# Seven-product feed-forward path: forming and splitting the four input block sums on the vector engine, with matching changes to buffer overlays, semaphore counts and modulation-fetch scheduling

A Trainium2 kernel in raw Bass, reviewed for correctness before it was run.

## The reference

~~~python
import jax, jax.numpy as jnp
from jax import lax
import numpy as np
D_MODEL = 1024
BATCH = 1
SEQ = 512
DEPTH = 2
HEAD_DIM = 64
A_HEADS = 8
A_KV_HEADS = 2
B_HEADS = 8
B_KV_HEADS = 2
IDX_HEADS = 8
IDX_DIM = 64
WINDOW = 128
BLOCK = 128
TOPK_MAX = 256
ROPE_THETA = 10000.0
D_FF = ((-(-8 * D_MODEL // 3)) + 255) // 256 * 256
ALPHA = (2.0 * DEPTH) ** 0.25
BETA = (8.0 * DEPTH) ** -0.25
A_Q = A_HEADS * HEAD_DIM
A_KV = A_KV_HEADS * HEAD_DIM
B_Q = B_HEADS * HEAD_DIM
B_KV = B_KV_HEADS * HEAD_DIM
I_Q = IDX_HEADS * IDX_DIM
I_K = IDX_DIM
I_W = IDX_HEADS
_PIECES = [A_Q, A_KV, A_KV, B_Q, B_KV, B_KV, I_Q, I_K]
SPLITS = [int(v) for v in np.cumsum(_PIECES)]
D_IN = SPLITS[-1] + I_W
kernel_name = "hybrid_swa_sink_dsa_deepnorm_adaln"
def layer_norm(x, g, b, eps=1e-5):
    xf = x.astype(jnp.float32)
    mu = jnp.mean(xf, -1, keepdims=True)
    var = jnp.mean(jnp.square(xf - mu), -1, keepdims=True)
    return ((xf - mu) * lax.rsqrt(var + eps) * g.astype(jnp.float32) + b.astype(jnp.float32)).astype(x.dtype)
def rms_norm(x, g, eps=1e-6):
    xf = x.astype(jnp.float32)
    ms = jnp.mean(jnp.square(xf), -1, keepdims=True)
    return (xf * lax.rsqrt(ms + eps) * g.astype(jnp.float32)).astype(x.dtype)
def rope(x, pos):
    half = x.shape[-1] // 2
    inv = ROPE_THETA ** (-jnp.arange(half, dtype=jnp.float32) / half)
    ang = pos.astype(jnp.float32)[..., None] * inv
    cos = jnp.cos(ang)[:, :, None, :]
    sin = jnp.sin(ang)[:, :, None, :]
    xf = x.astype(jnp.float32)
    x1, x2 = xf[..., :half], xf[..., half:]
    return jnp.concatenate([x1 * cos - x2 * sin, x2 * cos + x1 * sin], -1).astype(x.dtype)
def swa_with_sinks(q, k, v, sinks):
    B, S, H, D = q.shape
    KVH = k.shape[2]
    G = H // KVH
    nb = S // BLOCK
    qb = q.reshape(B, nb, BLOCK, KVH, G, D)
    kb = k.reshape(B, nb, BLOCK, KVH, D)
    vb = v.reshape(B, nb, BLOCK, KVH, D)
    pad = jnp.zeros_like(kb[:, :1])
    kk = jnp.concatenate([jnp.concatenate([pad, kb[:, :-1]], 1), kb], axis=2)
    vv = jnp.concatenate([jnp.concatenate([pad, vb[:, :-1]], 1), vb], axis=2)
    s = jnp.einsum('bnqhgd,bnkhd->bnhgqk', qb, kk).astype(jnp.float32) * (D ** -0.5)
    qi = jnp.arange(BLOCK)[:, None]
    kj = jnp.arange(2 * BLOCK)[None, :]
    delta = BLOCK + qi - kj
    band = (delta >= 0) & (delta < WINDOW)
    has_prev = (jnp.arange(nb) > 0)[:, None, None] | (kj >= BLOCK)[None]
    mask = band[None] & has_prev
    s = jnp.where(mask[None, :, None, None], s, -jnp.inf)
    sink = jnp.broadcast_to(sinks.astype(jnp.float32).reshape(1, 1, KVH, G, 1, 1), s.shape[:-1] + (1,))
    p = jax.nn.softmax(jnp.concatenate([s, sink], -1), axis=-1)[..., :-1].astype(v.dtype)
    o = jnp.einsum('bnhgqk,bnkhd->bnqhgd', p, vv)
    return o.reshape(B, S, H * D)
def dsa_sparse_attention(q, k, v, qi, ki, wi):
    B, S, H, D = q.shape
    KVH = k.shape[2]
    G = H // KVH
    nb = S // BLOCK
    topk = min(TOPK_MAX, S // 4)
    w_scaled = wi.astype(jnp.float32) * (IDX_HEADS ** -0.5 * IDX_DIM ** -0.5)
    bidx = jnp.arange(B)[:, None, None]
    key_pos = jnp.arange(S)
    def to_blocks(a):
        return a.reshape((B, nb, BLOCK) + a.shape[2:]).swapaxes(0, 1)
    def one_block(args):
        qb, qib, wb, n = args
        t = n * BLOCK + jnp.arange(BLOCK)
        rel = jax.nn.relu(jnp.einsum('bqhd,bsd->bqhs', qib, ki).astype(jnp.float32))
        score = jnp.einsum('bqhs,bqh->bqs', rel, wb)
        causal = key_pos[None, :] <= t[:, None]
        score = jnp.where(causal[None], score, -jnp.inf)
        _, sel = lax.top_k(score, topk)
        ks = k[bidx, sel]
        vs = v[bidx, sel]
        qg = qb.reshape(B, BLOCK, KVH, G, D)
        s = jnp.einsum('bqhgd,bqnhd->bqhgn', qg, ks).astype(jnp.float32) * (D ** -0.5)
        valid = (sel <= t[None, :, None])[:, :, None, None, :]
        s = jnp.where(valid, s, -jnp.inf)
        p = jax.nn.softmax(s, axis=-1).astype(v.dtype)
        o = jnp.einsum('bqhgn,bqnhd->bqhgd', p, vs)
        return o.reshape(B, BLOCK, H * D)
    out = lax.map(one_block, (to_blocks(q), to_blocks(qi), to_blocks(w_scaled), jnp.arange(nb)))
    return out.swapaxes(0, 1).reshape(B, S, H * D)
def hybrid_mixer(h, pos, w_in, sinks, g_a, g_b, w_o):
    B, S, _ = h.shape
    proj = h @ w_in
    qa, ka, va, qb, kb, vb, qi, ki, wi = jnp.split(proj, SPLITS, axis=-1)
    def heads(a, n):
        return a.reshape(B, S, n, -1)
    qa = rope(heads(qa, A_HEADS), pos)
    ka = rope(heads(ka, A_KV_HEADS), pos)
    va = heads(va, A_KV_HEADS)
    qb = rope(heads(qb, B_HEADS), pos)
    kb = rope(heads(kb, B_KV_HEADS), pos)
    vb = heads(vb, B_KV_HEADS)
    qi = rope(heads(qi, IDX_HEADS), pos)
    ki = rope(ki[:, :, None, :], pos)[:, :, 0, :]
    ya = swa_with_sinks(qa, ka, va, sinks)
    yb = dsa_sparse_attention(qb, kb, vb, qi, ki, wi)
    y = jnp.concatenate([rms_norm(ya, g_a), rms_norm(yb, g_b)], -1)
    return y @ w_o
def swiglu(h, w_gate, w_up, w_down):
    return (jax.nn.silu(h @ w_gate) * (h @ w_up)) @ w_down
def setup_inputs(seed: int = 0) -> dict:
    key = jax.random.key(seed)
    ks = jax.random.split(key, 20)
    f32 = jnp.float32
    nrm = lambda k, shape, s: jax.random.normal(k, shape, f32) * s
    x = nrm(ks[0], (BATCH, SEQ, D_MODEL), 1.0)
    c = nrm(ks[1], (BATCH, D_MODEL), 1.0)
    offset = jax.random.randint(ks[2], (BATCH, 1), 0, 1024, dtype=jnp.int32)
    positions = offset + jnp.arange(SEQ, dtype=jnp.int32)[None, :]
    w_ada = nrm(ks[3], (DEPTH, D_MODEL, 6 * D_MODEL), 0.5 * D_MODEL ** -0.5)
    b_ada = nrm(ks[4], (DEPTH, 6 * D_MODEL), 0.01)
    col_scale = np.ones((D_IN,), np.float32)
    col_scale[SPLITS[1]:SPLITS[2]] = BETA
    col_scale[SPLITS[4]:SPLITS[5]] = BETA
    w_in = nrm(ks[5], (DEPTH, D_MODEL, D_IN), D_MODEL ** -0.5) * jnp.asarray(col_scale)
    attn_sinks = nrm(ks[6], (DEPTH, A_HEADS), 1.0)
    g_a = 1.0 + nrm(ks[7], (DEPTH, A_Q), 0.02)
    g_b = 1.0 + nrm(ks[8], (DEPTH, B_Q), 0.02)
    w_o = nrm(ks[9], (DEPTH, A_Q + B_Q, D_MODEL), BETA * (A_Q + B_Q) ** -0.5)
    ln1_g = 1.0 + nrm(ks[10], (DEPTH, D_MODEL), 0.02)
    ln1_b = nrm(ks[11], (DEPTH, D_MODEL), 0.02)
    w_gate = nrm(ks[12], (DEPTH, D_MODEL, D_FF), D_MODEL ** -0.5)
    w_up = nrm(ks[13], (DEPTH, D_MODEL, D_FF), D_MODEL ** -0.5)
    w_down = nrm(ks[14], (DEPTH, D_FF, D_MODEL), BETA * D_FF ** -0.5)
    ln2_g = 1.0 + nrm(ks[15], (DEPTH, D_MODEL), 0.02)
    ln2_b = nrm(ks[16], (DEPTH, D_MODEL), 0.02)
    return {"x": x, "c": c, "positions": positions, "w_ada": w_ada, "b_ada": b_ada,
            "w_in": w_in, "attn_sinks": attn_sinks, "g_a": g_a, "g_b": g_b, "w_o": w_o,
            "ln1_g": ln1_g, "ln1_b": ln1_b, "w_gate": w_gate, "w_up": w_up, "w_down": w_down,
            "ln2_g": ln2_g, "ln2_b": ln2_b}
def reference(x, c, positions, w_ada, b_ada, w_in, attn_sinks, g_a, g_b, w_o,
              ln1_g, ln1_b, w_gate, w_up, w_down, ln2_g, ln2_b):
    c_act = jax.nn.silu(c)
    for l in range(DEPTH):
        mod = (c_act @ w_ada[l] + b_ada[l])[:, None, :]
        sh1, sc1, gt1, sh2, sc2, gt2 = jnp.split(mod, 6, axis=-1)
        h = x * (1.0 + sc1) + sh1
        y = hybrid_mixer(h, positions, w_in[l], attn_sinks[l], g_a[l], g_b[l], w_o[l])
        x = layer_norm(ALPHA * x + (1.0 + gt1) * y, ln1_g[l], ln1_b[l])
        h = x * (1.0 + sc2) + sh2
        y = swiglu(h, w_gate[l], w_up[l], w_down[l])
        x = layer_norm(ALPHA * x + (1.0 + gt2) * y, ln2_g[l], ln2_b[l])
    return x
_drawn_inputs = setup_inputs
def setup_inputs(seed=0):
    import zlib
    import numpy as np
    out = dict(_drawn_inputs(seed))
    spreads = {}
    factors = {'attn_sinks': 4.013, 'g_a': 6.032, 'g_b': 5.72}
    for name, (base, spread) in spreads.items():
        noise = np.random.default_rng([zlib.crc32(name.encode()), seed]).standard_normal(out[name].shape)
        drawn = base * np.exp(spread * noise) if base else spread * noise
        out[name] = __import__('jax').numpy.asarray(drawn.astype(out[name].dtype))
    for name, factor in factors.items():
        out[name] = (out[name] * factor).astype(out[name].dtype)
    return out
~~~

## The kernel before

This version passed the check below.

Parts that the change does not touch are left out, as marked.

~~~python
from contextlib import ExitStack
import numpy as np
import concourse.bass as bass
from concourse import mybir
F32 = mybir.dt.float32
F32R = mybir.dt.float32r
I32 = mybir.dt.int32
ALU = mybir.AluOpType
ACT = mybir.ActivationFunctionType
P = 128
D_MODEL, SEQ, DEPTH = 1024, 512, 2
HD = 64
HEADS = 8
KV_HEADS = 2
PAIRS = HEADS // KV_HEADS
TOPK = min(256, SEQ // 4)
D_FF = ((-(-8 * D_MODEL // 3)) + 255) // 256 * 256
ALPHA = (2.0 * DEPTH) ** 0.25
LN_EPS, RMS_EPS = 1e-5, 1e-6
ROPE_THETA = 10000.0
T = SEQ // P
KD = D_MODEL // P
HALF = D_MODEL // 2
FC = D_FF // P
FG = (12, FC - 12)
PW = 1024
CW = (512, 328, 512, 256, 512)
CK = (2, 2, 2, 4, 2)
CP = tuple(KD // k for k in CK)
C0P = tuple(sum(CP[:c]) for c in range(5))
WO_P = sum(CP)
GU_P = (WO_P + 8, WO_P + 8 + 2 * FG[0] + FG[0])
DN_P = (GU_P[0] + 2 * FG[0], GU_P[1] + 2 * FG[1])
NP = DN_P[1] + FG[1]
RING = 4
assert NP % RING == 0 and NP == 92 and D_MODEL == 1024 and SEQ == 512
PHASES = [(C0P[c], CP[c]) for c in range(5)] + [(WO_P, 4), (WO_P + 4, 4)]
# ... lines 38 to 40 left out
BANKS = {0: 0, 1: 4, 2: 0, 3: 0, WO0: 0, WO1: 4, DN00: 0, DN01: 4, DN10: 4, DN11: 0}
GU_BANK = (4, 0)
SEVEN = (1,)
SEVEN_F = FG[1]
UNIT_ROWS = HALF
COLS = SEQ // 2
A_BANK, C_BANK, E_BANK, GU_TEMP = (0, 1), 2, (4, 3), (6, 7)
def own_units():
    units = [("G1", 0), ("X", 0)]
    for f in range(SEVEN_F):
        units += [("S4", f - 1)] if f > 0 else []
        units += [("X", f + 1)] if f + 1 < SEVEN_F else []
    return units + [("S4", SEVEN_F - 1)]
OWN_UNITS = own_units()
SUMS = ("S2", "S4")
UNITS = [("A", t) for t in range(T)] + [("B", 0), ("B", 1), ("B", 3), ("B", 2)]
IDX_TILES = (3, 2, 1)
WO0_ORDER = (0, 3, 1, 2)
SC_AT = (None, 0, 256, 640)
SC_W = 1152
P_RING = 4
QB_BANK = 5
QB_FREE = 40
REDUCE_AT = 36
PAIRS_FROM = 48
PT_RING = 4
DVE_HEADS = (3, 7)
LAG_T, LAG_V = 3, 5
LAG_NORM, LAG_ROOT, LAG_SCALE, LAG_Y, LAG_SPLIT = 6, 7, 8, 11, 12
QB_FRONT = 3
QB_STEPS = (None,) * QB_FRONT + (1,) + tuple(4 + 5 * n // 2 for n in range((T - 1) * CP[4]))
ROPE_AT = tuple(QB_STEPS[CP[4] * t + CP[4] - 1] + 2 for t in range(T))
QB_AT = (9, 21, 30, 45)
ASIDE = range(2 * KD + 4, 3 * KD)
WO_AT = (42, 47, 52, 57)
GATE_AT = 63
GAIN_AT = (39, 44, 49, 54, 58, 60, 62, 64)
AFFINE_AT = (4, 8, 18, 28)
EARLY_ROUNDS = 2
INDEX_ROUNDS = 3
ROUNDS_AT = {1: [5 * n // 2 for n in range(TOPK // 8 - EARLY_ROUNDS)],
             2: [8, 12, 16, 19, 24, 26, 29] + [39, 41, 43, 46, 48, 50, 52],
             3: [1 + 13 * n // 4 for n in range(TOPK // 8 - EARLY_ROUNDS - INDEX_ROUNDS)]}
ROUND_TILES = {i: [t for t in IDX_TILES if i in ROUNDS_AT[t]] for i in range(64)}
MASKS_AT = {36: (1,), 41: (3,), 54: (2,)}
SH1, SC1, SH2, SC2, GT1, GT2 = range(6)
ADA_ORDER = ((0, SH1), (0, SC1), (0, SH2), (0, GT1), (0, SC2), (1, SH1), (1, SC1), (1, SH2), (1, SC2),
             (0, GT2), (1, GT1), (1, GT2))
ADA_COLUMNS = 8
SUM_FIRST = ((1, 3, 5, 7), (8, 9, 10))
VECTOR_FIRST = ((0, 2, 4, 6), (11, 12, 13, 14, 15))
MOD_WIDE = (P, 64)
TAKEN = -3.3e38
CUT = -3.1e38
NEG = -1.0e38
# ... lines 96 to 99 left out
def build_trunk(nc, x, c_col, positions, inv_freq, weights, w_ada, b_ada, b_gate, ln_col, ln_row, sinks, g_col, out):
    with ExitStack() as ctx:
        def sb(name, shape, dt=F32, on=ctx):
            return on.enter_context(nc.sbuf_tensor(name, shape, dt))
        def sem(name):
            return ctx.enter_context(nc.semaphore(name))
        bank = [ctx.enter_context(nc.psum_tensor(f"bank{i}", [P, 512], F32)) for i in range(8)]
        w_raw = sb("w_raw", [P, RING, PW])
        w_hi = sb("w_hi", [P, RING, PW], F32R)
        w_lo = sb("w_lo", [P, RING, PW], F32R)
        xs = sb("xs", [P, T, D_MODEL])
        with ExitStack() as behind:
            hT_hi_raw = sb("hT_hi_raw", [P, KD, SEQ], on=behind)
            hT_lo_raw = sb("hT_lo_raw", [P, KD, SEQ], on=behind)
            t4_lo = sb("t4_lo", [P, KD // 2, COLS], F32R, on=behind)
            sb("ada_slots", [P, RING - 1, PW], on=behind)
            t4_hi = sb("t4_hi", [P, KD // 2, COLS], F32R, on=behind)
            t2_hi = sb("t2_hi", [P, KD // 2, COLS], F32R, on=behind)
            sb("second_acc_and_gate", [P, 2, PW], on=behind)
            t1_hi = sb("t1_hi", [P, KD // 2, COLS], F32R, on=behind)
            t1_lo = sb("t1_lo", [P, KD // 2, COLS], F32R, on=behind)
        hT_hi = sb("hT_hi", [P, KD, SEQ], F32R)
        hT_lo = sb("hT_lo", [P, KD, SEQ], F32R)
        scratch = sb("scratch", [P, PW])
        ada_w = sb("ada_w", [P, RING, PW])
        ada_acc = sb("ada_acc", [P, 2, PW])
        gt_row = sb("gt_row", [P, D_MODEL])
        g_row = sb("g_row", [P, D_MODEL])
# ... lines 128 to 455 left out
        def _(pool):
            fetched = [2 * KD]
            def ada_fetch(upto):
                while fetched[0] < upto:
                    n = fetched[0]
                    if n in ASIDE:
                        fetched[0] += 1
                        continue
                    pool.wait_ge(ada_used, ring_place(n) - RING + 1)
                    if n < 2 * KD + RING:
                        pool.wait_ge(mod_reduced, 2)
# ... lines 467 to 473 left out
            def rope(l, c, t):
                pool.wait_ge(proj_evac, at_evac(l, c, t))
                if c == 0 and t == 0:
                    pool.wait_ge(h_lo, at_tile(2 * l, T - 1))
                if at_roped(l, c, t) > 1:
                    pool.wait_ge(roped, at_roped(l, c, t) - 1)
                rotate(nc.gpsimd, c, t).then_inc(rotated, 1)
                pool.wait_ge(rotated, at_roped(l, c, t))
                rotate_sum(nc.gpsimd, c, t).then_inc(roped, 1)
            def rope_keys(l, t):
                pool.wait_ge(proj_evac, at_evac(l, 3, t))
                pool.wait_ge(keys_roped, at_roped(l, 3, t) - 1)
                rotate(nc.gpsimd, 3, t).then_inc(keys_rotated, 1)
                pool.wait_ge(keys_rotated, T * l + t + 1)
                rotate_sum(nc.gpsimd, 3, t).then_inc(keys_roped, 1)
            def gain(l, j):
                p = l * NP + WO_P + j
# ... lines 491 to 494 left out
            def gained_low_half(l, j):
# ... lines 496 to 498 left out
                nc.gpsimd.tensor_tensor(w_lo[:, p % RING, :], w_raw[:, p % RING, :],
                                        w_hi[:, p % RING, :].bitcast(F32), ALU.subtract).then_inc(lo_ready, 1)
            def affine(stage, t):
                pool.wait_ge(row_in, 32 * stage)
                pool.wait_ge(x_transposed, at_tile(stage, t))
                for half in range(2):
                    cols = slice(half * HALF, (half + 1) * HALF)
# ... lines 506 to 508 left out
                for half in range(2):
                    cols = slice(half * HALF, (half + 1) * HALF)
                    m = nc.gpsimd.tensor_tensor(xs[:, t, cols], xs[:, t, cols], b_row[:, cols], ALU.add)
                m.then_inc(affine_done, 1)
            def ln_rows(stage):
                if stage > 1:
                    pool.wait_ge(affine_done, at_tile(stage - 2, T - 1))
                pool.dma_start(g_row[:], ln_row[stage - 1, 0:1, :].to_broadcast([P, D_MODEL])).then_inc(row_in, 16)
                pool.dma_start(b_row[:], ln_row[stage - 1, 1:2, :].to_broadcast([P, D_MODEL])).then_inc(row_in, 16)
            t_steps = [0]
            def t_op(out, a, b, op):
                t_steps[0] += 1
                nc.gpsimd.tensor_tensor(out, a, b, op).then_inc(t_step, 1)
                pool.wait_ge(t_step, t_steps[0])
            def input_sums(l):
                def hi(block):
                    return hT_hi[(slice(None),) + block].bitcast(F32)
                def lo(block):
                    return hT_lo[(slice(None),) + block].bitcast(F32)
                pool.wait_ge(piece_used, used(l, DN_P[0] - 1))
                pool.wait_ge(affine_done, at_tile(2 * l, T - 1))
                def own(x, block):
                    return x[(slice(None),) + block]
                t_op(t1_a, hi(b12), hi(b11), ALU.subtract)
                t_op(t1_b, lo(b12), lo(b11), ALU.subtract)
                t_op(t1_b, t1_a, t1_b, ALU.add)
                t_op(t2_b, hi(b22), t1_b, ALU.subtract)
                nc.gpsimd.tensor_tensor(t2_b, t2_b, lo(b22), ALU.add).then_inc(t_raw, 2)
                pool.wait_ge(t_raw, 4 * lap7(l) + 2)
                if l == 0:
                    ada_fetch(6 * DEPTH * KD - KD)
                pool.wait_ge(gt_taken, 2 * l + 2)
                t_op(t4_b, hi(b21), t2_b, ALU.subtract)
                nc.gpsimd.tensor_tensor(t4_b, t4_b, lo(b21), ALU.add).then_inc(t_raw, 1)
                t_op(own(hT_lo_raw, b12), lo(b22), lo(b12), ALU.subtract)
                t_op(own(hT_hi_raw, b12), hi(b22), hi(b12), ALU.subtract)
                nc.gpsimd.tensor_tensor(own(hT_lo_raw, b12), own(hT_hi_raw, b12), own(hT_lo_raw, b12), ALU.add)\
                    .then_inc(t_raw, 1)
            def weight_sums(l):
                for f in range(SEVEN_F):
                    gate = w_raw[:, slot(l, gate_piece(f)), :]
                    if f == 0:
                        pool.wait_ge(unit_lo, at_own(l, "G1", 0))
                    else:
                        pool.wait_ge(lo_ready, converted(l, up_piece(f - 1)))
                    pool.wait_ge(x_summed, 2 * at_f(l, f))
                    nc.gpsimd.tensor_tensor(gate[:, 0:HALF], x_row[:, HALF:PW], gate[:, 0:HALF], ALU.subtract)\
# ... lines 556 to 561 left out
                pool.wait_ge(p5_done, at_f(l, SEVEN_F - 1))
            nc.gpsimd.memset(minus_half[:], -0.5).then_inc(pool_step, 1)
            nc.gpsimd.memset(ident[:], 0.0).then_inc(pool_step, 1)
            nc.gpsimd.memset(band[:], 0.0).then_inc(pool_step, 1)
            nc.gpsimd.memset(ones[:], 1.0).then_inc(consts, 1)
            pool.wait_ge(pool_step, 3)
            nc.gpsimd.affine_select(out=ident[:], in_=ident[:], compare_op=ALU.not_equal, fill=1.0, base=0,
# ... lines 569 to 583 left out
            for l in range(DEPTH):
                if l == 0:
                    ada_fetch(2 * KD + RING)
                    pool.wait_ge(h_hi, at_tile(0, T - 1))
                    for i, n in enumerate(ASIDE):
                        pool.dma_start(aside[i], w_ada[n // KD, n % KD]).then_inc(aside_in[i], 16)
                    ada_fetch(3 * KD + 2)
                    for i in range(1, 4):
                        pool.wait_ge(aside_scaled, i + 1)
                        if i > 1:
                            pool.wait_ge(aside_summed, i - 1)
                        nc.gpsimd.tensor_tensor(aside[0], aside[0], aside[i], ALU.add).then_inc(aside_summed, 1)
                        if i == 2:
                            ada_fetch(3 * KD + RING)
# ... lines 598 to 605 left out
                for g in range(KV_HEADS):
                    other = slice((1 - g) * HD, (2 - g) * HD)
                    nc.gpsimd.memset(kT[other, :, g, :], 0.0).then_inc(keys_zeroed, 1)
                    pool.wait_ge(keys_zeroed, 2 * l + g + 1)
                if l == 0:
                    pool.wait_ge(small_in, 16 * 4)
                if l == 0:
                    ada_fetch(4 * KD + RING)
                    pool.wait_ge(ada_used, ASIDE[0])
                    nc.gpsimd.tensor_tensor(ada_acc[:, 0, :], ada_acc[:, 0, :], aside[0], ALU.add)\
                        .then_inc(aside_summed, 1)
# ... lines 617 to 633 left out
                    if i in WO_AT:
                        gained_low_half(l, WO_AT.index(i))
                if l == 0:
                    ada_fetch(5 * KD + RING)
                ln_rows(2 * l + 1)
                for t in range(T):
                    rsqrt(l, 8 + t)
                if l == 0:
                    base = 5 * KD + RING
                    turns = FG[0] // 2 - int(0 in SEVEN)
                    with pool.Fori(0, turns) as i:
                        for j in range(KD):
                            pool.wait_ge(ada_used, i * KD + (ring_place(base + j) - RING + 1))
                            pool.dma_start(ada_w[:, j % RING, :], w_ada[i + (base + j) // KD, (base + j) % KD])\
                                .then_inc(ada_in[j % RING], 16)
                    fetched[0] = base + KD * turns
                    if l not in SEVEN:
                        ada_fetch(6 * DEPTH * KD)
                if l in SEVEN:
                    input_sums(l)
                    if l == 0:
                        pool.wait_ge(ada_used, ring_place(6 * DEPTH * KD - KD))
                    weight_sums(l)
                    if l == 0:
                        pool.wait_ge(unit_lo, at_own(l, "S4", SEVEN_F - 1))
                        pool.wait_ge(p4_done, at_f(l, SEVEN_F - 1))
                        ada_fetch(6 * DEPTH * KD)
                ln_rows(2 * l + 2)
                for t in range(T if l + 1 < DEPTH else T - 1):
                    rsqrt(l, 12 + t)
        @block.tensor
        def _(pe):
            nc.tensor.sem_inc(piece_used, RING)
            def wait_piece(l, p):
                pe.wait_ge(hi_ready, converted(l, p))
                pe.wait_ge(lo_ready, converted(l, p))
            def split_product(dst, a_hi, a_lo, b_hi, b_lo, first, last):
                pe.matmul(dst, a_hi, b_hi, start=first, stop=False)
                pe.matmul(dst, a_hi, b_lo, start=False, stop=False)
                return pe.matmul(dst, a_lo, b_hi, start=False, stop=last)
            def transpose_x(stage, t, b0):
# ... lines 675 to 677 left out
                else:
                    pe.wait_ge(xhat_ready, at_tile(stage - 1, t))
                if t >= 2:
                    pe.wait_ge(h_scaled_dve, scaled_dve(stage, t - 2))
                    pe.wait_ge(h_scaled_act, at_tile(stage, t - 2))
                for k in range(KD):
                    m = pe.transpose(bank[b0 + 2 * (t % 2) + k // 4][:, (k % 4) * P:(k % 4 + 1) * P],
                                     xs[:, t, k * P:(k + 1) * P], ident[:])
                m.then_inc(x_transposed, 1)
            def reduce_mod(g, b):
                pe.wait_ge(ada_used, ring_place((g + 1) * KD))
                if g == 2:
                    pe.wait_ge(aside_summed, 4)
# ... lines 691 to 709 left out
            def spread_gate(l, which, b):
                g = ADA_ORDER.index((l, (GT1, GT2)[which]))
                pe.wait_ge(ada_used, ring_place((g + 1) * KD))
                for half in range(2):
                    m = pe.matmul(bank[b + half][:], ones[:], ada_acc[:, acc_of(g), half * 512:(half + 1) * 512],
                                  start=True, stop=True)
                m.then_inc(gt_spread, 1)
            def fresh_piece(dst, l, p, a_hi, a_lo, rows, k0, nk, width, first, last):
                s = slot(l, p)
                pe.wait_ge(hi_ready, converted(l, p))
# ... lines 720 to 1003 left out
            def out_first(l, t):
# ... lines 1005 to 1011 left out
                for j in range(n):
# ... lines 1013 to 1020 left out
                    if t == WO0_ORDER[-1]:
                        m.then_inc(piece_used, 1)
                if t != WO0_ORDER[-1]:
                    m.then_inc(tile_done, 1)
# ... lines 1025 to 1051 left out
            def gate_up_seven(l):
                parts = {"G1": (hT_hi, hT_lo, b11), "G2": (hT_hi, hT_lo, b21), "S4": (hT_hi, hT_lo, b22),
                         "S3": (hT_hi, hT_lo, b12)}
                rows = {"S1": (t1_hi, t1_lo), "S2": (t2_hi, t2_lo), "U2": (t4_hi, t4_lo)}
                def product(dst, kind, f, first, last):
                    if kind in rows:
                        m_hi, m_lo = rows[kind]
# ... lines 1059 to 1090 left out
                        pe.wait_ge(gu1_ready, at_f(l, f - 2))
                    product(a_sum(f), "G1", f, True, True).then_inc(p1_done, 1)
                def p6(f):
                    if f == 0:
                        pe.wait_ge(t_lo_ready, 4 * lap7(l) + 2)
                    pe.wait_ge(c_seeded, at_f(l, f))
                    product(a_sum(f), "S2", f, False, True).then_inc(p6_done, 1)
                def p7(f):
                    if f == 0:
                        pe.wait_ge(t_lo_ready, 4 * lap7(l) + 3)
                    pe.wait_ge(p16_taken, at_f(l, f))
                    product(a_sum(f), "S3", f, False, True).then_inc(p7_done, 1)
                def p4(f):
                    if f == 0:
                        pe.wait_ge(t_lo_ready, 4 * lap7(l) + 4)
                    pe.wait_ge(p167_taken, at_f(l, f))
                    product(a_sum(f), "U2", f, False, True).then_inc(p4_done, 1)
                def p2(f):
                    pe.wait_ge(c_seeded, at_f(l, f))
                    product(c_sum, "G2", f, False, True).then_inc(p2_done, 1)
                def p5(f):
                    if f == 0:
                        pe.wait_ge(t_lo_ready, 4 * lap7(l) + 1)
                        pe.wait_ge(z_done, at_z(l, DN01, 0))
                    if f >= 2:
                        pe.wait_ge(gate2_summed, at_f(l, f - 2))
                    product(e_sum(f), "S1", f, True, True).then_inc(p5_done, 1)
                def p3(f):
# ... lines 1119 to 1122 left out
                    else:
                        m.then_inc(piece_used, 3)
                pe.wait_ge(z_done, at_z(l, DN00, T - 1))
                for part in (p1, p5, p6, p2, p7):
# ... lines 1127 to 1140 left out
            def gate_up(l, g):
                s0 = slot(l, GU_P[g])
                b0 = GU_BANK[g]
                def first_product(j, half):
                    cols = slice(half * 256, (half + 1) * 256)
                    dst = bank[b0 + j][:, cols]
                    s = (s0 + j) % RING
                    def product_of(w_part, h_part, first=False, last=False):
                        for k in range(KD):
                            m = pe.matmul(dst, w_part[:, s, k * P:(k + 1) * P], h_part[:, k, cols],
# ... lines 1151 to 1156 left out
                    if j == 0:
                        pe.wait_ge(h_hi, at_tile(2 * l + 1, 2 * half + 1))
                    product_of(w_hi, hT_hi, first=True)
                    if j == 0:
                        pe.wait_ge(lo_ready, converted(l, GU_P[g]))
                        product_of(w_lo, hT_hi)
                        pe.wait_ge(h_lo, at_tile(2 * l + 1, 2 * half + 1))
                        return product_of(w_hi, hT_lo, last=True)
                    product_of(w_hi, hT_lo)
# ... lines 1166 to 1178 left out
                def reduce_ada(i):
                    pe.wait_ge(ada_used, i * KD + ring_place(5 * KD))
                    for k in range(KD):
                        m = pe.transpose(bank[2 + k // 4][:, k % 4 * P:(k % 4 + 1) * P],
                                         ada_acc[:, 1, k * P:(k + 1) * P], ident[:])
                    m.then_inc(mod_reduced, 1)
                if g == 0:
                    for half in range(2):
                        for j in range(4):
                            m = first_product(j, half)
                            if half == 1:
                                m.then_inc(piece_used, 1)
                            elif j == 1:
                                transpose_x(2 * l + 1, T - 1, 0)
# ... lines 1193 to 1304 left out
        def _(act):
# ... lines 1306 to 1381 left out
            def relu(l, i, h):
                act.wait_ge(idx_scored, 24 * l + 8 * i + h + 1)
                part = index_bank(h)[:, 0:(IDX_TILES[i] + 1) * P]
                nc.scalar.activation(part, part, ACT.Relu).then_inc(relu_done, 1)
            def exponential(l, u, h):
                lo, hi = keys_of(UNITS[u])
# ... lines 1388 to 1438 left out
            def feed(l, g):
# ... lines 1440 to 1442 left out
                with act.Fori(0, FG[g] // 2) as i:
                    for f in range(2):
                        act.wait_ge(piece_used, i * 4 + used(l, p0 + 2 * f))
                        nc.scalar.activation(silu_g[:, f, :], bank[GU_BANK[g] + 2 * f][:], ACT.Silu)\
                            .then_inc(gate_read, 1)
                        for j in (2 * f + 4, 2 * f + 5):
                            s = (s0 + j) % RING
                            act.wait_ge(raw_in[s], i * 16 + 16 * ((l * NP + p0 + j) // RING + 1))
                            act.wait_ge(piece_used, i * 4 + (l * NP + p0 + j + 1))
                            nc.scalar.activation(w_hi[:, s, :], w_raw[:, s, :], ACT.Copy).then_inc(hi_ready, 1)
                        act.wait_ge(gu_ready, i * 2 + (f0 + f + 1 + 2))
                        nc.scalar.activation(gu_hi[:, bass.ds(i * 2 + f, 1), :], gu[:, f:f + 1, :], ACT.Copy)\
                            .then_inc(gu_hi_ready, 1)
                conv[0] += 4 * (FG[g] // 2)
            def split_input(l, n):
                hi, raw = ((t1_hi[:], t1_b), (t2_hi[:], t2_b), (t4_hi[:], t4_b),
                           (hT_hi[(slice(None),) + b12], hT_lo_raw[(slice(None),) + b12]))[n]
                act.wait_ge(t_raw, 4 * lap7(l) + (2, 2, 3, 4)[n])
                if n == 1:
                    act.wait_ge(gt_spread, 2 * l + 2)
                elif n == 2 and l == 0:
                    act.wait_ge(ada_used, ring_place(6 * DEPTH * KD - KD))
                nc.scalar.activation(hi, raw, ACT.Copy).then_inc(t_hi_ready, 1)
            def feed_seven(l):
                def entry(f, s):
                    if f == 0:
                        act.wait_ge(piece_used, used(l, GU_P[1] - RING + s))
                def first_unit():
                    raw_ready(act, l, gate_piece(0))
                    entry(0, 0)
                    nc.scalar.activation(unit_in(w_hi, "G1", 0), w_raw[:, slot(l, gate_piece(0)), 0:HALF], ACT.Copy)\
# ... lines 1474 to 1482 left out
                def z_unit(f):
                    act.wait_ge(weights_summed, at_sum(l, "S2", f))
                    entry(f, 1)
                    if f > 0:
                        act.wait_ge(p6_done, at_f(l, f - 1))
                        act.wait_ge(p2_done, at_f(l, f - 1))
                    nc.scalar.activation(both_in(w_hi, "S2", f), w_raw[:, slot(l, gate_piece(f)), :], ACT.Copy)\
# ... lines 1490 to 1516 left out
                def take_p16(f):
                    act.wait_ge(p6_done, at_f(l, f))
                    if f >= 2:
                        act.wait_ge(gate2_summed, at_f(l, f - 2))
# ... lines 1521 to 1596 left out
            for l in range(DEPTH):
# ... lines 1598 to 1636 left out
                for t in range(2, T):
                    build_h(2 * l + 1, t, 0, GU_P[0] + 4)
                feed(l, 0)
                act.wait_ge(h_lo, at_tile(2 * l + 1, T - 1))
                act.wait_ge(h_hi, at_tile(2 * l + 1, T - 1))
                act.dma_start(scratch[:], b_gate[2 * l + 1].to_broadcast([P, D_MODEL])).then_inc(gate_in[1], 16)
                if l in SEVEN:
                    for n, upto in enumerate((DN_P[0] + 8, DN_P[0] + 9, DN_P[0] + 10, DN_P[0] + 11)):
                        convert(l, upto)
                        split_input(l, (0, 1, 3, 2)[n])
                    convert(l, GU_P[1])
                    feed_seven(l)
                else:
                    convert(l, GU_P[1] + 4)
                    feed(l, 1)
                convert(l, NP)
                if l + 1 < DEPTH:
                    for t in range(2):
                        build_h(2 * l + 2, t, 4, 0)
# ... lines 1656 to 1663 left out
        def _(dve):
# ... lines 1665 to 1671 left out
            def convert(l, upto):
                while conv[0] < min(l * NP + upto, DEPTH * NP):
# ... lines 1674 to 1678 left out
                    nc.vector.tensor_tensor(w_lo[:, p % RING, :], w_raw[:, p % RING, :],
                                            w_hi[:, p % RING, :].bitcast(F32), ALU.subtract).then_inc(lo_ready, 1)
                    conv[0] += 1
            def ada_group(g, k0=0, k1=KD):
                for k in range(k0, k1):
                    n = g * KD + k
                    if k > 0:
                        dve.wait_ge(ada_used, ring_place(n))
                    ada_piece(n, k, g)
            def first_vector(g):
# ... lines 1689 to 1707 left out
            def ada_piece(n, k, g):
                dve.wait_ge(ada_in[n % RING], 16 * ring_lap(n))
                acc = ada_acc[:, acc_of(g), :]
                if k == 0:
                    if g == 11:
                        dve.wait_ge(gt_spread, 2)
                    elif g >= 2:
                        dve.wait_ge(mod_reduced, columns_to(g - 2))
                    nc.vector.tensor_scalar(acc, ada_w[:, n % RING, :], cc[:, 1, 0:1], None, ALU.mult)\
                        .then_inc(ada_used, 1)
                else:
                    nc.vector.scalar_tensor_tensor(out=acc, in0=ada_w[:, n % RING, :], scalar=cc[:, 1, k:k + 1],
                                                   in1=acc, op0=ALU.mult, op1=ALU.add).then_inc(ada_used, 1)
            def take_mod(g, b):
                dve.wait_ge(mod_reduced, columns_to(g))
# ... lines 1723 to 2026 left out
            def feed(l, g):
# ... lines 2028 to 2031 left out
                def low_half(i, j):
                    s = (s0 + j) % RING
                    dve.wait_ge(hi_ready, i * 4 + converted(l, p0 + j))
                    nc.vector.tensor_tensor(w_lo[:, s, :], w_raw[:, s, :], w_hi[:, s, :].bitcast(F32),
                                            ALU.subtract).then_inc(lo_ready, 1)
                def ada_pieces(i, acc, k0, k1):
                    for k in range(k0, k1):
                        n = 4 * KD + k
                        dve.wait_ge(ada_in[n % RING], i * (16 * KD // RING) + 16 * ring_lap(n))
                        if k == 0:
                            m = nc.vector.tensor_scalar(acc, ada_w[:, n % RING, :], cc[:, 1, 0:1], None, ALU.mult)
                        else:
                            dve.wait_ge(ada_used, i * KD + ring_place(n))
                            m = nc.vector.scalar_tensor_tensor(out=acc, in0=ada_w[:, n % RING, :],
                                                               scalar=cc[:, 1, k:k + 1], in1=acc,
                                                               op0=ALU.mult, op1=ALU.add)
                        m.then_inc(ada_used, 1)
                for i0, i1 in ((0, 1), (1, 5), (5, 6)) if with_ada else ((0, FG[g] // 2),):
                    with dve.Fori(i0, i1) as i:
                        for f in range(2):
                            if with_ada and i0 > 0:
                                ada_pieces(i, ada_acc[:, acc_of(4 + i0), :], 4 * f, 4 * f + 4)
                            low_half(i, 2 * f + 4)
                            dve.wait_ge(piece_used, i * 4 + used(l, p0 + 2 * f + 1))
                            dve.wait_ge(gate_read, i * 2 + (f0 + f + 1 + 2))
                            nc.vector.tensor_tensor(gu[:, f, :], bank[GU_BANK[g] + 2 * f + 1][:], silu_g[:, f, :],
                                                    ALU.mult).then_inc(gu_ready, 1)
# ... lines 2059 to 2068 left out
                                nc.vector.tensor_reduce(mod_sum[:, 4 * half:4 * half + 4],
                                                        bank[2 + half][:].rearrange("p (k s) -> p k s", k=4),
                                                        mybir.AxisListType.X, ALU.add).then_inc(mod_summed, 1)
                            dve.wait_ge(mod_summed, i * 2)
                            nc.vector.tensor_tensor(mod[:, bass.ds(i + 4, 1), :], mod_sum[:].unsqueeze(1),
                                                    modb[:, bass.ds(i + 4, 1), :], ALU.add).then_inc(mod_taken, 1)
                if with_ada:
                    dve.wait_ge(mod_taken, ADA_COLUMNS)
                conv[0] += 4 * (FG[g] // 2)
            def split_input(l, n):
                hi, lo, raw = ((t1_hi[:], t1_lo[:], t1_b), (t2_hi[:], t2_lo[:], t2_b), (t4_hi[:], t4_lo[:], t4_b),
                               tuple(x[(slice(None),) + b12] for x in (hT_hi, hT_lo, hT_lo_raw)))[n]
                dve.wait_ge(t_raw, 4 * lap7(l) + (2, 3, 3, 4)[n])
                dve.wait_ge(t_hi_ready, 4 * lap7(l) + (1, 2, 4, 3)[n])
                nc.vector.tensor_tensor(lo, raw, hi.bitcast(F32), ALU.subtract).then_inc(t_lo_ready, 1)
            def sum_weights(l, f):
                gate, up = w_raw[:, slot(l, gate_piece(f)), :], w_raw[:, slot(l, up_piece(f)), :]
                raw_ready(dve, l, up_piece(f))
                raw_ready(dve, l, gate_piece(f))
                nc.vector.tensor_tensor(x_row[:, HALF:PW], up[:, 0:HALF], up[:, HALF:PW], ALU.add).then_inc(x_summed, 1)
                nc.vector.tensor_tensor(x_row[:, 0:HALF], gate[:, 0:HALF], up[:, 0:HALF], ALU.subtract)\
                    .then_inc(x_summed, 1)
            def low_first(l):
                dve.wait_ge(unit_hi, at_own(l, "G1", 0))
                nc.vector.tensor_tensor(unit_in(w_lo, "G1", 0), w_raw[:, slot(l, gate_piece(0)), 0:HALF],
                                        unit_in(w_hi, "G1", 0).bitcast(F32), ALU.subtract).then_inc(unit_lo, 1)
            def low_y(l, f):
                dve.wait_ge(hi_ready, converted(l, up_piece(f - 1)))
# ... lines 2097 to 2099 left out
            def low_z(l, f):
                dve.wait_ge(hi_ready, converted(l, gate_piece(f)))
                dve.wait_ge(weights_summed, at_sum(l, "S4", f))
                nc.vector.tensor_tensor(both_in(w_lo, "S2", f), w_raw[:, slot(l, gate_piece(f)), :],
                                        both_in(w_hi, "S2", f).bitcast(F32), ALU.subtract).then_inc(lo_ready, 1)
            def low_x(l, f):
                dve.wait_ge(unit_hi, at_own(l, "X", f))
                nc.vector.tensor_tensor(both_in(w_lo, "S1", f), x_row, both_in(w_hi, "S1", f).bitcast(F32),
                                        ALU.subtract).then_inc(unit_lo, 1)
                dve.wait_ge(unit_lo, at_own(l, "X", f))
            def low_s4(l, f):
                dve.wait_ge(unit_hi, at_own(l, "S4", f))
                nc.vector.tensor_tensor(unit_in(w_lo, "S4", f), s4_row[f % 2], unit_in(w_hi, "S4", f).bitcast(F32),
                                        ALU.subtract).then_inc(unit_lo, 1)
            def low_last_u2(l):
                f = SEVEN_F - 1
                dve.wait_ge(hi_ready, converted(l, up_piece(f)))
                nc.vector.tensor_tensor(unit_in(w_lo, "U2", f), w_raw[:, slot(l, up_piece(f)), HALF:PW],
                                        unit_in(w_hi, "U2", f).bitcast(F32), ALU.subtract).then_inc(lo_ready, 1)
            def feed_seven(l):
                def gu_temp(f):
                    return bank[GU_TEMP[f % 2]]
                def sum_gate2(f):
                    if f < SEVEN_F - 1:
                        dve.wait_ge(p3_done, at_p3(l, f))
                    else:
                        dve.wait_ge(piece_used, used(l, DN_P[1] - 1))
                    dve.wait_ge(p16_taken, at_f(l, f))
                    nc.vector.tensor_tensor(silu_out[:, COLS:SEQ], bank[E_BANK[f % 2]][:, 0:COLS], p16_copy[f % 2],
# ... lines 2129 to 2204 left out
            for l in range(DEPTH):
# ... lines 2206 to 2257 left out
                take_gate(l, 1, 4)
                for t in range(2, T):
                    affine(2 * l + 1, t)
                    convert(l, DN_P[0] + 4 + t)
                for half in range(2):
                    q = DN00 + half
                    if l not in SEVEN:
                        convert(l, PHASES[q][0] + PHASES[q][1] + (3, 2)[half])
                    elif half == 0:
                        convert(l, DN_P[0] + 6)
                        if l == 0:
                            ada_group(10, 0, 4)
                        convert(l, DN_P[0] + 9)
                        split_input(l, 0)
                    else:
                        if l == 0:
                            ada_group(10, 4)
                        convert(l, DN_P[0] + 10)
                        split_input(l, 1)
                        convert(l, DN_P[0] + 11)
                        split_input(l, 3)
                        split_input(l, 2)
                        sum_weights(l, 0)
                        convert(l, GU_P[1])
                        low_first(l)
                        low_z(l, 0)
                        low_x(l, 0)
                    for t in range(T):
                        residual(l, q, t, True)
                    if (l, half) == (0, 0) and l not in SEVEN:
                        ada_group(10)
                if l in SEVEN:
                    feed_seven(l)
                else:
                    convert(l, GU_P[1] + 4)
                    feed(l, 1)
                convert(l, DN_P[1] + 5)
                if l == 0:
                    if l in SEVEN:
                        dve.wait_ge(p6_done, at_f(l, SEVEN_F - 1))
                    ada_group(11)
                for t in range(T):
                    convert(l, DN_P[1] + 5 + t)
                    residual(l, DN10, t, False)
                convert(l, NP)
                if l + 1 < DEPTH:
                    last_tiles(l, DN11, 4)
                else:
                    for t in range(T):
                        residual(l, DN11, t, False)
# ... lines 2308 to 2343 left out
def kernel(x, c, positions, w_ada, b_ada, w_in, attn_sinks, g_a, g_b, w_o,
# ... lines 2345 to 2375 left out
    for name, a in arrays.items():
        a = np.ascontiguousarray(a)
        ins[f"in_{name}"] = a
        aps[name] = nc.dram_tensor(f"in_{name}", a.shape, mybir.dt.from_np(a.dtype), kind="ExternalInput").ap()
    out = nc.dram_tensor("trunk_out", (T, P, D_MODEL), F32, kind="ExternalOutput").ap()
# ... lines 2381 to 2384 left out
~~~

## The change

The change moves the four block sums that the seven-product gate/up stage needs from the GPSIMD queue to the vector engine. That engine already finishes the preceding affine step and the low halves. One tuple, `T_ORDER`, now gives the order in which the sums are formed, rounded and split, and the waits on `t_raw` and `t_hi_ready` and the tensor engine's waits for S3 and U2 are derived from it, with one `t_raw` increment per sum. `t2_hi` moves to the second half of `ada_acc`, and the modulation groups are rescheduled so that the same code can serve layer 0 if it is ever added to `SEVEN`.

~~~diff
--- before.py
+++ after.py
@@ -51,8 +51,9 @@
         units += [("S4", f - 1)] if f > 0 else []
         units += [("X", f + 1)] if f + 1 < SEVEN_F else []
     return units + [("S4", SEVEN_F - 1)]
 OWN_UNITS = own_units()
+T_ORDER = (0, 1, 2, 3)
 SUMS = ("S2", "S4")
 UNITS = [("A", t) for t in range(T)] + [("B", 0), ("B", 1), ("B", 3), ("B", 2)]
 IDX_TILES = (3, 2, 1)
 WO0_ORDER = (0, 3, 1, 2)
@@ -113,10 +114,11 @@
             hT_lo_raw = sb("hT_lo_raw", [P, KD, SEQ], on=behind)
             t4_lo = sb("t4_lo", [P, KD // 2, COLS], F32R, on=behind)
             sb("ada_slots", [P, RING - 1, PW], on=behind)
             t4_hi = sb("t4_hi", [P, KD // 2, COLS], F32R, on=behind)
+            sb("first_acc", [P, PW], on=behind)
             t2_hi = sb("t2_hi", [P, KD // 2, COLS], F32R, on=behind)
-            sb("second_acc_and_gate", [P, 2, PW], on=behind)
+            sb("gate_row", [P, PW], on=behind)
             t1_hi = sb("t1_hi", [P, KD // 2, COLS], F32R, on=behind)
             t1_lo = sb("t1_lo", [P, KD // 2, COLS], F32R, on=behind)
         hT_hi = sb("hT_hi", [P, KD, SEQ], F32R)
         hT_lo = sb("hT_lo", [P, KD, SEQ], F32R)
@@ -514,37 +516,8 @@
                 if stage > 1:
                     pool.wait_ge(affine_done, at_tile(stage - 2, T - 1))
                 pool.dma_start(g_row[:], ln_row[stage - 1, 0:1, :].to_broadcast([P, D_MODEL])).then_inc(row_in, 16)
                 pool.dma_start(b_row[:], ln_row[stage - 1, 1:2, :].to_broadcast([P, D_MODEL])).then_inc(row_in, 16)
-            t_steps = [0]
-            def t_op(out, a, b, op):
-                t_steps[0] += 1
-                nc.gpsimd.tensor_tensor(out, a, b, op).then_inc(t_step, 1)
-                pool.wait_ge(t_step, t_steps[0])
-            def input_sums(l):
-                def hi(block):
-                    return hT_hi[(slice(None),) + block].bitcast(F32)
-                def lo(block):
-                    return hT_lo[(slice(None),) + block].bitcast(F32)
-                pool.wait_ge(piece_used, used(l, DN_P[0] - 1))
-                pool.wait_ge(affine_done, at_tile(2 * l, T - 1))
-                def own(x, block):
-                    return x[(slice(None),) + block]
-                t_op(t1_a, hi(b12), hi(b11), ALU.subtract)
-                t_op(t1_b, lo(b12), lo(b11), ALU.subtract)
-                t_op(t1_b, t1_a, t1_b, ALU.add)
-                t_op(t2_b, hi(b22), t1_b, ALU.subtract)
-                nc.gpsimd.tensor_tensor(t2_b, t2_b, lo(b22), ALU.add).then_inc(t_raw, 2)
-                pool.wait_ge(t_raw, 4 * lap7(l) + 2)
-                if l == 0:
-                    ada_fetch(6 * DEPTH * KD - KD)
-                pool.wait_ge(gt_taken, 2 * l + 2)
-                t_op(t4_b, hi(b21), t2_b, ALU.subtract)
-                nc.gpsimd.tensor_tensor(t4_b, t4_b, lo(b21), ALU.add).then_inc(t_raw, 1)
-                t_op(own(hT_lo_raw, b12), lo(b22), lo(b12), ALU.subtract)
-                t_op(own(hT_hi_raw, b12), hi(b22), hi(b12), ALU.subtract)
-                nc.gpsimd.tensor_tensor(own(hT_lo_raw, b12), own(hT_hi_raw, b12), own(hT_lo_raw, b12), ALU.add)\
-                    .then_inc(t_raw, 1)
             def weight_sums(l):
                 for f in range(SEVEN_F):
                     gate = w_raw[:, slot(l, gate_piece(f)), :]
                     if f == 0:
@@ -639,9 +612,9 @@
                 for t in range(T):
                     rsqrt(l, 8 + t)
                 if l == 0:
                     base = 5 * KD + RING
-                    turns = FG[0] // 2 - int(0 in SEVEN)
+                    turns = FG[0] // 2 - 2 * int(0 in SEVEN)
                     with pool.Fori(0, turns) as i:
                         for j in range(KD):
                             pool.wait_ge(ada_used, i * KD + (ring_place(base + j) - RING + 1))
                             pool.dma_start(ada_w[:, j % RING, :], w_ada[i + (base + j) // KD, (base + j) % KD])\
@@ -649,16 +622,18 @@
                     fetched[0] = base + KD * turns
                     if l not in SEVEN:
                         ada_fetch(6 * DEPTH * KD)
                 if l in SEVEN:
-                    input_sums(l)
                     if l == 0:
-                        pool.wait_ge(ada_used, ring_place(6 * DEPTH * KD - KD))
+                        ada_fetch(10 * KD)
+                        pool.wait_ge(ada_used, ring_place(10 * KD))
+                    elif 0 in SEVEN:
+                        ada_fetch(6 * DEPTH * KD)
                     weight_sums(l)
                     if l == 0:
                         pool.wait_ge(unit_lo, at_own(l, "S4", SEVEN_F - 1))
                         pool.wait_ge(p4_done, at_f(l, SEVEN_F - 1))
-                        ada_fetch(6 * DEPTH * KD)
+                        ada_fetch(11 * KD + RING)
                 ln_rows(2 * l + 2)
                 for t in range(T if l + 1 < DEPTH else T - 1):
                     rsqrt(l, 12 + t)
         @block.tensor
@@ -1096,14 +1071,14 @@
                     pe.wait_ge(c_seeded, at_f(l, f))
                     product(a_sum(f), "S2", f, False, True).then_inc(p6_done, 1)
                 def p7(f):
                     if f == 0:
-                        pe.wait_ge(t_lo_ready, 4 * lap7(l) + 3)
+                        pe.wait_ge(t_lo_ready, 4 * lap7(l) + T_ORDER.index(3) + 1)
                     pe.wait_ge(p16_taken, at_f(l, f))
                     product(a_sum(f), "S3", f, False, True).then_inc(p7_done, 1)
                 def p4(f):
                     if f == 0:
-                        pe.wait_ge(t_lo_ready, 4 * lap7(l) + 4)
+                        pe.wait_ge(t_lo_ready, 4 * lap7(l) + T_ORDER.index(2) + 1)
                     pe.wait_ge(p167_taken, at_f(l, f))
                     product(a_sum(f), "U2", f, False, True).then_inc(p4_done, 1)
                 def p2(f):
                     pe.wait_ge(c_seeded, at_f(l, f))
@@ -1456,13 +1431,9 @@
                 conv[0] += 4 * (FG[g] // 2)
             def split_input(l, n):
                 hi, raw = ((t1_hi[:], t1_b), (t2_hi[:], t2_b), (t4_hi[:], t4_b),
                            (hT_hi[(slice(None),) + b12], hT_lo_raw[(slice(None),) + b12]))[n]
-                act.wait_ge(t_raw, 4 * lap7(l) + (2, 2, 3, 4)[n])
-                if n == 1:
-                    act.wait_ge(gt_spread, 2 * l + 2)
-                elif n == 2 and l == 0:
-                    act.wait_ge(ada_used, ring_place(6 * DEPTH * KD - KD))
+                act.wait_ge(t_raw, 4 * lap7(l) + T_ORDER.index(n) + 1)
                 nc.scalar.activation(hi, raw, ACT.Copy).then_inc(t_hi_ready, 1)
             def feed_seven(l):
                 def entry(f, s):
                     if f == 0:
@@ -1642,9 +1613,9 @@
                 act.dma_start(scratch[:], b_gate[2 * l + 1].to_broadcast([P, D_MODEL])).then_inc(gate_in[1], 16)
                 if l in SEVEN:
                     for n, upto in enumerate((DN_P[0] + 8, DN_P[0] + 9, DN_P[0] + 10, DN_P[0] + 11)):
                         convert(l, upto)
-                        split_input(l, (0, 1, 3, 2)[n])
+                        split_input(l, T_ORDER[n])
                     convert(l, GU_P[1])
                     feed_seven(l)
                 else:
                     convert(l, GU_P[1] + 4)
@@ -2045,9 +2016,13 @@
                             m = nc.vector.scalar_tensor_tensor(out=acc, in0=ada_w[:, n % RING, :],
                                                                scalar=cc[:, 1, k:k + 1], in1=acc,
                                                                op0=ALU.mult, op1=ALU.add)
                         m.then_inc(ada_used, 1)
-                for i0, i1 in ((0, 1), (1, 5), (5, 6)) if with_ada else ((0, FG[g] // 2),):
+                late_ada = 0 in SEVEN and (l, g) == (1, 0)
+                for i0, i1 in ((0, 1), (1, 5), (5, 6)) if with_ada else \
+                        ((0, 2), (2, 4), (4, 6)) if late_ada else ((0, FG[g] // 2),):
+                    if late_ada and i0 > 0:
+                        ada_group(11, 2 * i0 - 4, 2 * i0)
                     with dve.Fori(i0, i1) as i:
                         for f in range(2):
                             if with_ada and i0 > 0:
                                 ada_pieces(i, ada_acc[:, acc_of(4 + i0), :], 4 * f, 4 * f + 4)
@@ -2074,13 +2049,41 @@
                                                     modb[:, bass.ds(i + 4, 1), :], ALU.add).then_inc(mod_taken, 1)
                 if with_ada:
                     dve.wait_ge(mod_taken, ADA_COLUMNS)
                 conv[0] += 4 * (FG[g] // 2)
+            t_steps = [0]
+            def input_sum(l, n):
+                def hi(block):
+                    return hT_hi[(slice(None),) + block].bitcast(F32)
+                def lo(block):
+                    return hT_lo[(slice(None),) + block].bitcast(F32)
+                def part(out, a, b, op):
+                    t_steps[0] += 1
+                    nc.vector.tensor_tensor(out, a, b, op).then_inc(t_step, 1)
+                    dve.wait_ge(t_step, t_steps[0])
+                def last(out, a, b):
+                    nc.vector.tensor_tensor(out, a, b, ALU.add).then_inc(t_raw, 1)
+                    dve.wait_ge(t_raw, 4 * lap7(l) + T_ORDER.index(n) + 1)
+                if n == 0:
+                    dve.wait_ge(piece_used, used(l, DN_P[0] - 1))
+                    part(t1_a, hi(b12), hi(b11), ALU.subtract)
+                    part(t1_b, lo(b12), lo(b11), ALU.subtract)
+                    last(t1_b, t1_a, t1_b)
+                elif n == 1:
+                    part(t2_b, hi(b22), t1_b, ALU.subtract)
+                    last(t2_b, t2_b, lo(b22))
+                elif n == 2:
+                    part(t4_b, hi(b21), t2_b, ALU.subtract)
+                    last(t4_b, t4_b, lo(b21))
+                else:
+                    hi_raw, lo_raw = (x[(slice(None),) + b12] for x in (hT_hi_raw, hT_lo_raw))
+                    part(lo_raw, lo(b22), lo(b12), ALU.subtract)
+                    part(hi_raw, hi(b22), hi(b12), ALU.subtract)
+                    last(lo_raw, hi_raw, lo_raw)
             def split_input(l, n):
                 hi, lo, raw = ((t1_hi[:], t1_lo[:], t1_b), (t2_hi[:], t2_lo[:], t2_b), (t4_hi[:], t4_lo[:], t4_b),
                                tuple(x[(slice(None),) + b12] for x in (hT_hi, hT_lo, hT_lo_raw)))[n]
-                dve.wait_ge(t_raw, 4 * lap7(l) + (2, 3, 3, 4)[n])
-                dve.wait_ge(t_hi_ready, 4 * lap7(l) + (1, 2, 4, 3)[n])
+                dve.wait_ge(t_hi_ready, 4 * lap7(l) + T_ORDER.index(n) + 1)
                 nc.vector.tensor_tensor(lo, raw, hi.bitcast(F32), ALU.subtract).then_inc(t_lo_ready, 1)
             def sum_weights(l, f):
                 gate, up = w_raw[:, slot(l, gate_piece(f)), :], w_raw[:, slot(l, up_piece(f)), :]
                 raw_ready(dve, l, up_piece(f))
@@ -2263,21 +2266,19 @@
                     q = DN00 + half
                     if l not in SEVEN:
                         convert(l, PHASES[q][0] + PHASES[q][1] + (3, 2)[half])
                     elif half == 0:
-                        convert(l, DN_P[0] + 6)
-                        if l == 0:
-                            ada_group(10, 0, 4)
+                        for n in T_ORDER[:3]:
+                            input_sum(l, n)
                         convert(l, DN_P[0] + 9)
-                        split_input(l, 0)
+                        input_sum(l, T_ORDER[3])
+                        for n in T_ORDER[:2]:
+                            split_input(l, n)
                     else:
-                        if l == 0:
-                            ada_group(10, 4)
                         convert(l, DN_P[0] + 10)
-                        split_input(l, 1)
+                        for n in T_ORDER[2:]:
+                            split_input(l, n)
                         convert(l, DN_P[0] + 11)
-                        split_input(l, 3)
-                        split_input(l, 2)
                         sum_weights(l, 0)
                         convert(l, GU_P[1])
                         low_first(l)
                         low_z(l, 0)
@@ -2292,11 +2293,9 @@
                     convert(l, GU_P[1] + 4)
                     feed(l, 1)
                 convert(l, DN_P[1] + 5)
                 if l == 0:
-                    if l in SEVEN:
-                        dve.wait_ge(p6_done, at_f(l, SEVEN_F - 1))
-                    ada_group(11)
+                    ada_group(10 if l in SEVEN else 11)
                 for t in range(T):
                     convert(l, DN_P[1] + 5 + t)
                     residual(l, DN10, t, False)
                 convert(l, NP)
~~~

## The check

The check is the build for the chip, then a run in the instruction-level simulator with its race detector on. The run must end, and the outputs must be finite and agree with the reference within bounds. The ways it can end:

A. it passes
B. a data race: two accesses to the same memory (SBUF, PSUM or DRAM) that nothing orders, a PSUM bank conflict among them
C. a semaphore race: a wait that different increments can meet, or an increment or clear that is not ordered with a wait and can change what the wait sees
D. deadlock or hang: instructions wait on each other for ever, whether the build finds the cycle, the simulator stops, or the run times out
E. NaN or inf turns up in an output or on the way
F. wrong values: finite, but they differ from the reference by more than the check allows
G. a read of memory that was never written or still holds another tile's data, or an access out of bounds
H. the build refuses the kernel: no space, an operand or instruction that the hardware rules do not allow, or a check of the builder such as low-precision accumulation
I. the chip stops the program with an error

## The review, before the run

**What is live.** `SEVEN` is still `(1,)`, so `0 in SEVEN` is false.
- `turns` stays at 6.
- `late_ada` is false, and the chained conditional falls to `((0, FG[g] // 2),)`.
- `ada_group(10 if l in SEVEN else 11)` is group 11 in layer 0, as before.
- The pool's new `ada_fetch` branches do not run, so layer 0 is unchanged.
- In layer 1 the pool goes straight to `weight_sums`.

**Counts.** `lap7(1)` should be 0, as only one layer is in `SEVEN`.
- `t_raw` gets one increment per sum, to 1, 2, 3, 4. ACT waits `T_ORDER.index(n) + 1` and splits in the same order.
- `t_hi_ready` rises in order 0, 1, 2, 3, and DVE waits for the same indices.
- `t_lo_ready` rises in that order. PE waits 1 for S1, 2 for S2, 4 for S3 (`index(3)+1`) and 3 for U2 (`index(2)+1`). Each names the right tensor.
- `t_step` is now raised and waited on only by DVE.

**Ordering inside the sums.** Each `part` and each `last` waits on its own increment, so every same-engine read after write is closed. `split_input` appears to write `lo` over `raw`.
- `t1_b` is read by sum 1, and `t2_b` by sum 2, before splits 0 and 1.
- Sum 3 overwrites block b12 of hT only after sum 0 has read it.
- G1, G2 and S4 read b11, b21 and b22, which stay intact.

**PE against hT.** `dve.wait_ge(piece_used, used(l, DN_P[0] - 1))` is the wait the pool had. It ends the first group's reads of b12. It also carries PE's `h_lo` waits, so hT is visible to DVE.

**Waits the pool lost.** `affine_done` for stage 2l+1 is DVE's own earlier work, and `gt_taken` follows DVE's `take_gate(l, 1, 4)`. Knowledge the pool held should reach DVE through the `rsqrt` results used by the normalisation.

**Overlays.** The offsets add up. `first_acc` plus `t2_hi` replaces `t2_hi` plus half of a `[P, 2, PW]` gap, and `gate_row` still covers `gt_row`. `t2_hi` now lies on `ada_acc[:, 1, :]`.
- In layer 1 the accumulators serve only the two gate spreads. `take_gate(l, 1, 4)` must follow the last spread, and `t_raw` carries that to ACT. The removed `gt_spread` wait is therefore implied.
- `t4_b` appears to lie on `scratch`, which `take_gate` has consumed.
- `t4_hi` covers ada slot 3, which was consumed in layer 0.

**Deadlock.** Piece numbers here are relative to `DN_P[0]`.
- Before the sums DVE has converted through piece 6. That required piece 2 to be used, so the `piece_used` wait is already met.
- Split 1 in half 0 needs ACT past piece 8, hence PE past piece 4. Its low half is ready.
- Split 3 now precedes `convert(l, DN_P[0] + 11)`. It needs ACT past piece 10, hence PE past piece 6. DVE converted piece 6 before the sums.
- `sum_weights(l, 0)` needs the raw slots of pieces 8 and 9, whose low halves are done. No cycle appears.

**Pool afterwards.** `weight_sums` starts at `unit_lo` for G1, which DVE raises after all four splits. The later `ln_rows` refill of `g_row` follows `p5_done`.

**Numerics and operands.** The fp32 expressions are the same, on `tensor_tensor` with SBUF operands. The F32R rounding writes are unchanged.

**Least trust.** The first write of `t1_a`, probably over `g_row`, follows DVE's own affine read of `g_row` with no explicit `affine_done` wait in `input_sum`. The scale and the shift of an affine form a read-after-write pair on `xs`, so a wait between them should close the read of `g_row`. The read of `b_row` is closed by the `t_step` wait before `t1_b` is written. This relies on in-order completion on the vector queue, which the Trainium skill's ScalarE/VectorE strict-FIFO statement in "PSUM — Partial Sum Buffer" supports. The body of DVE's `affine` is not shown.

Chances: A 0.85, B 0.06, C 0.01, D 0.03, E 0.005, F 0.02, G 0.01, H 0.01, I 0.005.
Forecast: A

## The result

The version passed the check. It also gave the right result on a Trainium2 chip.

## Which parts matter

Each of these was run through the same check:

- the change without its part at lines 518 to 655 (from `t_steps = [0]`) of the kernel before: failed with a data race ("RaceCondition: Single-core race (core 0) / WRITE(g_row) without proper synchronization with prior op WRITE(g_row) which is Pool instruction #282, but this WRITE is only synchronized with Pool instructions through #281. / Prior Instruction I-674 :  PL TensorTensor wait:S[affine_done]>=12 out=[dt.float32@g_row_set:[[1024, 128], [1, 1024]]] in=[dt.float32@hT_hi_set+256:[[4096, 128], [512, 4], [1, 256]], dt.float32@hT_hi_set:[[4096, 128], [512, 4], [1, 256]]] op=AluOpType.subtract  update:S[t_step]++1")
- the change without its part at lines 1105 to 1646 (from `pe.wait_ge(t_lo_ready, 4 * lap7(l) + 4)`) of the kernel before: failed with a data race ("RaceCondition: Single-core race (core 0) / READ(t4_hi) without proper synchronization with prior op WRITE(t4_hi) which is Activation instruction #831, but this READ is only synchronized with Activation instructions through #829. / Prior Instruction I-9078 : ACT Activation wait:S[t_raw]>=3 out=[dt.float32r@t4_hi_set:[[1024, 128], [1, 1024]]] in=[dt.float32@scratch_set:[[1024, 128], [1, 1024]], 0, 1, 0] func=ActivationFunctionType.Copy  update:S[t_hi_ready]++1")

## Why

**What runs.** `SEVEN` is `(1,)`, so `0 in SEVEN` is false. `turns` stays at 6, `late_ada` is false, and layer 0 keeps its old path. The live change is in layer 1: the sums, their rounding and splits, and the overlays. The branches for layer 0 in `SEVEN` were not run.

**One owner for the sums.** The new `input_sum` runs on the vector engine, and the pool's `input_sums` is gone. The run without the edits at lines 518 to 655 kept the pool's copy beside the new one. It failed with a race of two writes to `g_row`.

The prior write there is a Pool subtract of two blocks of `hT_hi` that raises `t_step`, which is the old first `t_op` on `t1_a`. The other write, by the code, is the vector engine's `part(t1_a, ...)`, though the message does not name its engine. That write was ordered after Pool instruction #281 but not #282. This fits the view that the vector queue already follows the pool's earlier work.

**One order on both sides.** `t_raw`, `t_hi_ready` and `t_lo_ready` are plain counters, so a value stands for a sum by its place in the producer's order, and a consumer has to count by that order.
- The vector engine forms and splits in `T_ORDER`.
- ACT splits with `split_input(l, T_ORDER[n])`.
- The vector engine waits `dve.wait_ge(t_hi_ready, 4 * lap7(l) + T_ORDER.index(n) + 1)`.
- The tensor engine waits `T_ORDER.index(3) + 1 = 4` for S3 and `T_ORDER.index(2) + 1 = 3` for U2.

The run without the edits at lines 1105 to 1646 left ACT on the order `(0, 1, 3, 2)` while the vector engine used the new one. Its third ACT split was then sum 3. A wait of 3 for `t4_hi` was met one split too early: the read was covered through Activation #829, and the write was #831. By the code that reader is the vector engine's split of sum 2.

The same message prints `wait:S[t_raw]>=3`, so `lap7(1)` is 0. It also shows `scratch` as the input of that split, so `t4_b` lies on `scratch`.

**Reads after writes on one queue.** Every `part` waits on `t_step` and every `last` waits on `t_raw`. By the Trainium skill's "VectorE: DVE Perf Modes", the engine's drain alone does not make such a read safe. Omitting one of these waits was not run.

**Blocks written in place.** Sum 3 overwrites block b12 of `hT_hi` and `hT_lo`, and sum 0 reads that block. Sum 0 comes first and its reads are closed. `dve.wait_ge(piece_used, used(l, DN_P[0] - 1))` ends the tensor engine's use of b12 for the first group. A `T_ORDER` with 3 ahead of 0 would break the values. That was not run.

**Overlays.** `first_acc` and `gate_row` keep the total size, and `t2_hi` moves to the second half of `ada_acc`. ACT no longer waits on `gt_spread`. Its `t_raw` wait follows `take_gate(l, 1, 4)` in the vector engine's code, which should follow the last spread. The body of `take_gate` is left out, so this link rests on the race detector's clean pass.

**Progress.** The loop over t = 2, 3 ends with `convert(l, DN_P[0] + 7)`, so the low halves of down pieces 0 to 6 exist before the sums. ACT reaches its last split after piece 10, which with a ring of 4 needs piece 6 used. That piece's low half is already there.

**Not settled.** The left-out runs remove whole groups of edits. They show that neither of these two groups can be left out of the change, not that each wait is needed. The close of the `g_row` reads before `t1_a` is written rests on lines left out and on the clean run.

## On a chip

Here the chip run was made and gave the right result on a Trainium2, as the result states. Nothing shown says whether the race detector would report a dependent vector instruction that lacks a wait on its predecessor: the skill page on VectorE reports stale same-engine reads on trn2 without a semaphore, and the code has a wait after each step of the sums. Nothing shown says whether the change is faster.

## The review in hindsight

The forecast was right. The step that decided it was the count: "ACT waits `T_ORDER.index(n) + 1` and splits in the same order", followed by a check of each tensor-engine wait against the tensor it reads. The run that left ACT on the old order shows that this agreement carries the kernel. The guess "`t4_b` appears to lie on `scratch`" is confirmed by the tool's operand list. The guess that the pool's knowledge reaches the vector engine fits the first message, where a `g_row` write is ordered through Pool #281.

The place named as least trusted, the first write over `g_row`, is indeed where the tool reported a race once the pool's copy stayed. The cause there was a second writer, not the affine read that the review weighed. The review closed that affine read by inference from code it could not see, and said so. The strict-FIFO statement it cited for in-order completion speaks of the order of the queue and does not by itself say that instructions complete in order. No flaw in the kernel is shown.

## What to carry to other kernels

When work moves from one engine to another, remove the old producer in the same step: a run with both copies raced on the first shared buffer. Where a counting semaphore stands for several results, check that the producer, each relay and each consumer take them in the same order, because a correct count in another order names another tensor. After such a move to the vector engine, put each dependent step behind a wait or an explicit drain that covers the step it depends on, since the skill page on VectorE says the drain after every op does not make a same-engine read safe.
